# A change to a kernel

A Trainium2 kernel in raw Bass. Each change is traced through the code before it is run; then its result is given, and at the end why.

## The inputs

From the reference program:

~~~python
D_MODEL = 1024
BATCH = 1
SEQ = 512
DEPTH = 2
DEC_BATCH = 8
DEC_SEQ = 16
PAST_LEN = 1024
CHUNK = 64
N_EVEN = (DEPTH + 1) // 2
N_ODD = DEPTH // 2
H_A = 4
DK_A = 64
DV_A = 128
R_A = 16
GATE_NORM_A = 16.0
A_QK = H_A * DK_A
A_V = H_A * DV_A
H_B = 8
D_B = 64
B_W = H_B * D_B
BAND_CHUNKS = 8
WIN_B = BAND_CHUNKS * CHUNK
MAX_REL = 128
H_C = 16
D_C = 64
C_W = H_C * D_C
Q_BLOCK = 128
FOX_BIAS_INIT = 2.0
D_FF = 2816
EPS = 1e-6
E_IN = 2 * A_QK + 2 * A_V + R_A + 3 * B_W
O_IN = 3 * C_W + H_C
kernel_name = "hybrid_streaming_gla_band_fox_macaron"
_drawn_inputs = setup_inputs
def setup_inputs(seed: int = 0) -> dict:
    key = jax.random.key(seed)
    ks = iter(jax.random.split(key, 32))
    def nrm(shape, scale):
        return jax.random.normal(next(ks), shape, jnp.float32) * scale
    lb = min(WIN_B, PAST_LEN)
    return {
        "x_prompt": nrm((BATCH, SEQ, D_MODEL), 1.0),
        "x_sample": nrm((DEC_BATCH, DEC_SEQ, D_MODEL), 1.0),
        "state_gla": nrm((N_EVEN, DEC_BATCH, H_A, DK_A, DV_A), 0.5),
        "cache_band_k": nrm((N_EVEN, DEC_BATCH, lb, H_B, D_B), 1.0),
        "cache_band_v": nrm((N_EVEN, DEC_BATCH, lb, H_B, D_B), 1.0),
        "cache_fox_k": nrm((N_ODD, DEC_BATCH, PAST_LEN, H_C, D_C), 1.0),
        "cache_fox_v": nrm((N_ODD, DEC_BATCH, PAST_LEN, H_C, D_C), 1.0),
        "cache_fox_logf": jax.nn.log_sigmoid(FOX_BIAS_INIT + nrm((N_ODD, DEC_BATCH, PAST_LEN, H_C), 1.0)),
        "norm_g": 1.0 + nrm((DEPTH, 3, D_MODEL), 0.05),
        "ffn_w_gu": nrm((DEPTH, 2, D_MODEL, 2 * D_FF), D_MODEL ** -0.5),
        "ffn_w_down": nrm((DEPTH, 2, D_FF, D_MODEL), D_FF ** -0.5),
        "even_w_in": nrm((N_EVEN, D_MODEL, E_IN), D_MODEL ** -0.5),
        "gla_w_alpha_up": nrm((N_EVEN, R_A, A_QK), R_A ** -0.5),
        "gla_b_alpha": nrm((N_EVEN, A_QK), 0.1),
        "gla_norm_g": 1.0 + nrm((N_EVEN, DV_A), 0.05),
        "band_rel_bias": nrm((N_EVEN, H_B, 2 * MAX_REL + 1), 0.5),
        "even_w_out": nrm((N_EVEN, A_V + B_W, D_MODEL), (A_V + B_W) ** -0.5),
        "odd_w_in": nrm((N_ODD, D_MODEL, O_IN), D_MODEL ** -0.5),
        "fox_b_f": FOX_BIAS_INIT + nrm((N_ODD, H_C), 0.1),
        "odd_w_out": nrm((N_ODD, C_W, D_MODEL), C_W ** -0.5),
        "final_norm_g": 1.0 + nrm((D_MODEL,), 0.05),
    }
def setup_inputs(seed=0):
    import zlib
    import numpy as np
    out = dict(_drawn_inputs(seed))
    spreads = {}
    factors = {}
    for name, (base, spread) in spreads.items():
        noise = np.random.default_rng([zlib.crc32(name.encode()), seed]).standard_normal(out[name].shape)
        drawn = base * np.exp(spread * noise) if base else spread * noise
        out[name] = __import__('jax').numpy.asarray(drawn.astype(out[name].dtype))
    for name, factor in factors.items():
        out[name] = (out[name] * factor).astype(out[name].dtype)
    return out
~~~

## The kernel

This version passes the check below. Parts that the changes do not touch are left out, as marked.

~~~python
import numpy as np
import concourse.bass as bass
from concourse import mybir
from contextlib import ExitStack
F32 = mybir.dt.float32
F32R = mybir.dt.float32r
BF16 = mybir.dt.bfloat16
I32 = mybir.dt.int32
ALU = mybir.AluOpType
ACT = mybir.ActivationFunctionType
P = 128
D_MODEL, SEQ, DEC_BATCH, DEC_SEQ, PAST = 1024, 512, 8, 16, 1024
T = SEQ + DEC_BATCH * DEC_SEQ
TT = T // P
# ... lines 15 to 17 left out
FF_A = 12
FF_B = D_FF // P - FF_A
CHUNK, WIN = 64, 512
H_A, DK, DV = 4, 64, 128
# ... lines 22 to 49 left out
def trunk_program(nc, ins, outs):
# ... lines 51 to 62 left out
    def place(name, shape, dt, at):
        return nc.alloc_sbuf_tensor_at(name, shape, dt, offset=at)
# ... lines 65 to 84 left out
    ident = const("ident", [P, P])
    ones = const("ones", [P, P])
    mean_model = const("mean_model", [P, 1])
    mean_head = const("mean_head", [P, 1])
    gains = const("gains", [P, (NORMS + 1) * KT])
    keep16 = const("keep16", [P, P])
# ... lines 91 to 96 left out
    rs = [const(f"rs{i}", [P, 20]) for i in range(4)]
# ... lines 98 to 108 left out
    keep64 = const("keep64", [P, P])
    own_rows = const("own_rows", [P, DEC_BATCH])
    w_alpha = const("w_alpha", [R_A + 1, H_A * DK])
    head_gain = const("head_gain", [P, 1])
    chunk_last = const("chunk_last", [P, 2, 16])
    at_e = (c_at[0] + 63) // 64 * 64
    end = nc.sbuf_usable_end
    tile_b = T * 4
    inv_rms = place("inv_rms", [P, T], F32, at_e + 7 * tile_b)
    qa = place("qa", [P, 2, T], F32, at_h)
    ka = place("ka", [P, 2, T], F32, at_h + 2 * tile_b)
    ag = place("ag", [P, 4, T], F32, at_h + 4 * tile_b)
    va = place("va", [P, TT, 512], F32, at_h + 8 * tile_b)
    qb = place("qb", [P, 4, T], F32, at_h + 12 * tile_b)
    kb = place("kb", [P, 4, T], F32, at_h + 16 * tile_b)
    vb = place("vb", [P, TT, 512], F32, at_h + 20 * tile_b)
    ls_tmp = place("ls_tmp", [P, TT * 256], F32, at_g)
    decay = place("decay", [P, 2, T], F32, at_g)
    o_head = place("o_head", [P, H_A, T], F32, at_g)
# ... lines 128 to 137 stand in the diff
    att = place("att", [P, TT, 512], F32, at_xn)
    k_own = place("k_own", [P, DEC_BATCH, 256], F32, at_xn + 10240)
    s_hist = place("s_hist", [P, 9, 2, P], F32, at_xn + 18432)
    k_tok = place("k_tok", [P, TT, 256], F32, at_g + 2 * tile_b)
    s_dec = place("s_dec", [P, DEC_BATCH, 2, P], F32, at_xn + 32768)
    RING = 5
    kv_ring = [place(f"kv_ring{r}", [P, 4, 512], F32, at_w + r * SLAB * 4) for r in range(RING)]
    p_s = place("p_s", [P, 2, 2, SEQ], F32, at_w + RING * SLAB * 4)
    def attention_tiles(tag, at_prompt, at_sample, cols):
        t = {}
        t["p_bias"] = place(tag + "_p_bias", [P, 2, 2, SEQ], F32, at_prompt)
        t["p_pt"] = place(tag + "_p_pt", [P, 2, 2, SEQ], F32, at_prompt + 8192)
        t["s_pt"] = place(tag + "_s_pt", [P, cols], F32, at_prompt + 16384)
        assert at_prompt + 16384 + cols * 4 <= end
        t["s_s"] = [place(f"{tag}_s_s{u}", [P, cols], F32, at_sample + u * cols * 4) for u in range(2)]
# ... lines 153 to 156 left out
    band_tiles = attention_tiles("band", at_e, at_g, WIN + P)
    fox_tiles = attention_tiles("fox", at_dead, at_g, PAST + P)
    qc = place("qc", [P, KT, T], F32, at_hid[1])
    kc = place("kc", [P, KT, T], F32, at_hid[1] + KT * tile_b)
    vc = place("vc", [P, TT, D_MODEL], F32, at_hid[1] + 2 * KT * tile_b)
    clf = place("clf", [P, 8, P], F32, at_e)
    after_w = place("after_w", [P, 1024], F32, at_e + 4096)
    c_after = place("c_after", [P, 1024], F32, at_e + 8192)
    upto_w = place("upto_w", [P, SEQ], F32, at_e + 12288)
    lf_tok = place("lf_tok", [P, TT, H_C], F32, at_e + 14336)
    logit = place("logit", [H_C, T], F32, at_g)
    lf = place("lf", [H_C, T], F32, at_g + tile_b)
    lf_tmp = place("lf_tmp", [H_C, T], F32, at_g + 2 * tile_b)
    neg_f = place("neg_f", [H_C, T], F32, at_g + 3 * tile_b)
    ps = ctx.enter_context(nc.psum_tensor("ps", [P, 8, 512], F32))
    def unit_ap(u):
        return ps[:, 2 * u:2 * u + 2, 0:HALF]
    def flat(bank, n, cols):
        return ps[:, bank:bank + n, :].rearrange("p b c -> p (b c)")[:, 0:cols]
# ... lines 176 to 198 left out
    rs_step, diag_done = sem("rs_step"), sem("diag_done")
# ... lines 200 to 208 left out
    def load_slabs(sp, ph, kind, first, count, n0, fresh=0, given=0):
# ... lines 210 to 213 left out
        for s in range(given, fresh):
            src, width = slab_src(ph, kind, first + s)
            sp.dma_start(w_raw[:, (n0 + s) % 2, 0:width], src).then_inc(raw_loaded[(n0 + s) % 2], 16)
        with sp.Fori(fresh // 2, count // 2) as i:
            for u in range(2):
                one(first + 2 * i + u, n0 + 2 * i + u, (n0 + u) % 2)
# ... lines 220 to 224 left out
    def hi_next(i, step, u, n0, units_before, cols=SLAB):
# ... lines 226 to 229 left out
        nc.scalar.activation(w_hi[:, slot, 0:cols], w_raw[:, slot, 0:cols], ACT.Copy).then_inc(hi_done, 1)
    def lo_next(pool, n, slot, cols=SLAB):
        pool.wait_ge(hi_done, n + 1)
        nc.gpsimd.tensor_tensor(out=w_lo[:, slot, 0:cols], in0=w_raw[:, slot, 0:cols],
                                in1=w_hi[:, slot, 0:cols].bitcast(F32),
                                op=ALU.subtract).then_inc(lo_done, 1)
    def mm_tile(unit, slot, tile0, kts, a_hi, a_lo, before_k=None):
        last = None
        for k in range(kts):
# ... lines 239 to 242 left out
            for t, (w_part, a_part) in enumerate(terms):
                for half in range(2):
                    last = nc.tensor.matmul(ps[:, 2 * unit + half, 0:HALF], w_part[:, slot, w:w + P],
# ... lines 246 to 250 left out
    RS_OPS = 2 + 3 * 3
    def rs_chain(dve, src, c0, cols, done0):
        ms, y, a, b = (t[:, c0:c0 + cols] for t in rs)
        nc.vector.tensor_scalar(out=ms, in0=src, scalar1=EPS, scalar2=None, op0=ALU.add).then_inc(rs_step, 1)
        dve.wait_ge(rs_step, done0 + 1)
        nc.vector.tensor_scalar(out=y.bitcast(I32), in0=ms.bitcast(I32), scalar1=-0.5, scalar2=RSQRT_SEED,
                                op0=ALU.mult, op1=ALU.add).then_inc(rs_step, 1)
        n = done0 + 2
        for _ in range(3):
            dve.wait_ge(rs_step, n)
            nc.vector.tensor_tensor(out=a, in0=y, in1=y, op=ALU.mult).then_inc(rs_step, 1)
            dve.wait_ge(rs_step, n + 1)
            nc.vector.scalar_tensor_tensor(out=b, in0=a, scalar=-0.5, in1=ms, op0=ALU.mult,
                                           op1=ALU.mult).then_inc(rs_step, 1)
            dve.wait_ge(rs_step, n + 2)
            nc.vector.scalar_tensor_tensor(out=y, in0=b, scalar=1.5, in1=y, op0=ALU.add,
                                           op1=ALU.mult).then_inc(rs_step, 1)
            n += 3
    RS_NORM0 = {}
    at = 0
    for r in range(NORMS + 1):
        RS_NORM0[r] = at
# ... lines 273 to 279 stand in the diff
        DIAG0[r] = at
        at += TT
        if r < len(PLAN) and PLAN[r]["kind"] == "even":
            DIAG0["gla"] = at
            at += TT * H_A
    def norm_stats(pe, r, q0):
# ... lines 286 to 290 left out
        bank = 2 * ((q0 + 1) % 4)
        for tt in range(TT):
            last = nc.tensor.matmul(ps[:, bank, tt:tt + 1], sq_sum[:, tt * P:(tt + 1) * P], mean_model[:, :],
                                    start=True, stop=True)
        last.then_inc(stats_ready, 1)
    def norm_spread(pe, r, q0):
        pe.wait_ge(diag_done, DIAG0[r] + TT)
        bank = 2 * ((q0 + 1) % 4)
        for tt in range(TT):
            last = nc.tensor.matmul(flat(bank, 2, T)[:, tt * P:(tt + 1) * P], ones[:, :],
                                    gate[:, 0, tt * P:(tt + 1) * P], start=True, stop=True)
        last.then_inc(unit_ready, 1)
    def norm_dve(dve, r, q0):
        bank = 2 * ((q0 + 1) % 4)
        dve.wait_ge(stats_ready, r + 1)
        rs_chain(dve, ps[:, bank, 0:TT], 0, TT, RS_NORM0[r])
        dve.wait_ge(rs_step, RS_NORM0[r] + RS_OPS)
        for tt in range(TT):
            nc.vector.tensor_scalar(out=gate[:, 0, tt * P:(tt + 1) * P], in0=ident[:, :],
                                    scalar1=rs[1][:, tt:tt + 1], scalar2=None,
                                    op0=ALU.mult).then_inc(diag_done, 1)
# ... lines 312 to 314 left out
        nc.vector.tensor_copy(inv_rms[:, :], flat(bank, 2, T)).then_inc(unit_free, 1)
        dve.wait_ge(unit_free, q0 + 1)
    def final_norm(dve, q0):
        norm_dve(dve, NORMS, q0)
        dve.wait_ge(unit_ready, q0 + 1)
        for k in range(KT):
            nc.vector.scalar_tensor_tensor(out=y_out[:, k, :], in0=x_res[:, k, :],
                                           scalar=gains[:, NORMS * KT + k:NORMS * KT + k + 1],
                                           in1=flat(2 * ((q0 + 1) % 4), 2, T), op0=ALU.mult,
                                           op1=ALU.mult).then_inc(y_done, 1)
    def split_dve(dve, r, m, k0, side):
        hi, lo = xn[side]
        g_col = gains[:, r * KT + m:r * KT + m + 1] if isinstance(m, int) else gains[:, bass.ds(m + r * KT, 1)]
        nc.vector.tensor_scalar(out=row_of(hi, m), in0=row_of(x_res, m), scalar1=g_col, scalar2=None,
                                op0=ALU.mult).then_inc(xn_hi_done, 1)
        dve.wait_ge(xn_hi_done, m + (k0 + 1))
        nc.vector.scalar_tensor_tensor(out=row_of(lo, m), in0=row_of(x_res, m), scalar=g_col,
                                       in1=row_of(hi, m).bitcast(F32), op0=ALU.mult,
                                       op1=ALU.subtract).then_inc(xn_lo_done, 1)
    def add_dve(dve, m, q, u, coef):
        dve.wait_ge(unit_ready, q + 1)
        nc.vector.scalar_tensor_tensor(out=tile_of(x_res, m), in0=unit_ap(u), scalar=coef, in1=tile_of(x_res, m),
                                       op0=ALU.mult, op1=ALU.add).then_inc(unit_free, 1)
    def acc_dve(dve, m, u, sq_base):
# ... lines 339 to 341 left out
        nc.vector.tensor_tensor(out=sq_sum[:, :], in0=sq_sum[:, :], in1=gate[:, u % 2, :],
                                op=ALU.add).then_inc(acc_done, 1)
    def sq_act(act, m, u, sq_base):
# ... lines 345 to 350 left out
        nc.scalar.activation(gate[:, u % 2, :], row_of(x_res, m), ACT.Square).then_inc(sq_done, 1)
# ... lines 352 to 407 left out
    def ffn_act(act, ph):
# ... lines 409 to 412 left out
        for kind, count, per, n0, q0 in ffn_segments(ph):
            if kind.startswith("up"):
                hb = h0 + (0 if kind == "up_a" else FF_A)
                def body(i, u, before):
# ... lines 417 to 421 left out
                    nc.scalar.activation(row_of(h_hi, s), prod[:, u, :], ACT.Copy).then_inc(h_hi_done, 1)
# ... lines 423 to 469 left out
    def ffn_dve(dve, ph):
# ... lines 471 to 473 left out
        for kind, count, per, n0, q0 in ffn_segments(ph):
            if kind.startswith("up"):
                hb = h0 + (0 if kind == "up_a" else FF_A)
                def body(s, u, g_unit, u_unit):
# ... lines 478 to 480 left out
                    nc.vector.tensor_tensor(out=halves(gate[:, u, :]), in0=unit_ap(g_unit % 4),
                                            in1=halves(inv_rms[:, :]), op=ALU.mult).then_inc(unit_free, 1)
                    dve.wait_ge(unit_ready, s * 2 + (q0 + 2))
                    nc.vector.tensor_tensor(out=halves(prod[:, u, :]), in0=unit_ap(u_unit % 4),
                                            in1=halves(inv_rms[:, :]), op=ALU.mult).then_inc(unit_free, 1)
                    dve.wait_ge(silu_done, s + (hb + 1))
                    dve.wait_ge(unit_free, s * 2 + (q0 + 2))
                    nc.vector.tensor_tensor(out=prod[:, u, :], in0=prod[:, u, :], in1=gate[:, u, :],
                                            op=ALU.mult).then_inc(prod_done, 1)
# ... lines 490 to 620 left out
    def proj_dve(dve, ph, small, fm_tiles, tok_dst, own):
# ... lines 622 to 634 left out
        for s in range(TOK_SLABS):
            dst = tok_dst(s)
            for tt in range(TT):
                dve.wait_ge(unit_ready, q0 + 4 * s + (1, 2, 4)[tt // 2])
                ins_ = nc.vector.tensor_scalar(out=dst[:, tt, :], in0=ps[:, (2 * q0 + tt) % 8, 0:256],
                                               scalar1=rs[1][:, tt:tt + 1], scalar2=None, op0=ALU.mult)
                if tt in (1, 3, 4):
                    ins_.then_inc(unit_free, 2 if tt == 4 else 1)
# ... lines 643 to 666 left out
    class Attention:
# ... lines 668 to 745 left out
        def load_sample_bias(self, sp, n):
            if n >= 2:
                sp.wait_ge(self.spt_ready, len(self.parts) * (n - 1))
            for cols, src in self.loads["sample_bias"](n):
                sp.dma_start(self.tiles["s_s"][n % 2][:, cols], src).then_inc(self.sbias_loaded[n % 2], 16)
# ... lines 751 to 769 left out
        def pe(self, pe):
# ... lines 771 to 773 left out
            def logits(i, it):
                g, n, cols = 8 * i + 2 * it, P * (it + 1), slice(it * P, (it + 1) * P)
                if g:
                    pe.wait_ge(self.max_step, g)
                for hh in range(2):
                    rows = slice(64 * hh, 64 * hh + 64)
# ... lines 780 to 796 left out
            def values(i, it):
# ... lines 798 to 800 left out
                for jt in range(it + 1):
                    for hh in range(2):
                        rows = slice(64 * hh, 64 * hh + 64)
# ... lines 804 to 853 left out
            def s_turn_out(n):
                pe.wait_ge(self.so_scaled, n + 1)
                nc.tensor.transpose(ps[:, 7, P:2 * P], s_o[:, :], ident[:, :]).then_inc(self.sot_ready, 1)
            self.run("pe", dict(S=logits, T=turn_probs, V=values, sS=s_logits, sT=s_turn_probs, sV=s_values,
                                sX=s_turn_out))
        def act(self, act, first_slab):
# ... lines 860 to 867 left out
            def copy_probs(i, l):
# ... lines 869 to 872 left out
                nc.scalar.activation(p_pt[:, hh, it % 2, 0:n], ps[:, 2, 0:n], ACT.Copy).then_inc(self.pt_copied, 1)
            def out_hi(i):
                act.wait_ge(self.o_ready, 4 * i + 4)
                nc.scalar.activation(self.o_hi[:, i + self.out0, 0:SEQ], ps[:, 3, 0:SEQ],
                                     ACT.Copy).then_inc(self.ot_hi, 1)
# ... lines 878 to 882 left out
            def s_copy_probs(n, part):
# ... lines 884 to 887 left out
                nc.scalar.activation(s_pt[:, t0 * P:(t0 + count) * P], ps[:, 4 + t0 // 4, 0:count * P],
                                     ACT.Copy).then_inc(self.spt_copied, 1)
            def s_out_hi(n):
                b, g = self.stream(n)
                act.wait_ge(self.sot_ready, n + 1)
                for hh in range(2):
                    nc.scalar.activation(self.out_ap(self.o_hi, b, g, hh), self.turned(hh),
                                         ACT.Copy).then_inc(self.sot_hi, 1)
            self.run("act", dict(E=exps, C=copy_probs, H=out_hi, sE=s_exps, sC=s_copy_probs, sH=s_out_hi,
                                 W=lambda i: first_slab()))
        def out_ap(self, t, b, g, hh):
            return t[64 * hh:64 * hh + 64, self.out0 + 4 * g:self.out0 + 4 * g + 4,
                     SEQ + b * DEC_SEQ:SEQ + (b + 1) * DEC_SEQ]
        def turned(self, hh):
            return ps[64 * hh:64 * hh + 64, 7, P:2 * P].rearrange("p (j h i) -> p j h i", j=4, h=2)[:, :, hh, :]
        def pool(self, pool):
            qz_s = self.tiles["qz_s"]
            pool.wait_ge(masks_cast, 5)
            def s_queries(n):
# ... lines 907 to 909 left out
                frames = self.q[:, 4 * g:4 * g + 4, SEQ + b * DEC_SEQ:SEQ + (b + 1) * DEC_SEQ]
                nc.gpsimd.tensor_tensor(out=qz_s[:, n % 2, :, :].rearrange("p j (h i) -> p j h i", h=2),
                                        in0=frames.unsqueeze(2).broadcast_to([P, 4, 2, DEC_SEQ]),
                                        in1=own_head[:, :].unsqueeze(1).unsqueeze(3).broadcast_to([P, 4, 2, DEC_SEQ]),
                                        op=ALU.mult).then_inc(self.sqz_done, 1)
            def scale_probs(i, l):
# ... lines 916 to 918 left out
                nc.gpsimd.tensor_scalar(out=tile, in0=tile, scalar1=row_inv[:, l:l + 1], scalar2=None,
                                        op0=ALU.mult).then_inc(self.scaled, 1)
            self.run("pool", dict(N=scale_probs, sQ=s_queries))
        def dve(self, dve):
            p_bias, s_s, s_o = (self.tiles[t] for t in ("p_bias", "s_s", "s_o"))
            def maxes(i, l):
# ... lines 925 to 932 left out
                nc.vector.tensor_tensor_reduce(out=p_s[:, hh, it % 2, 0:n], in0=p_bias[:, i % 2, hh, b0:b0 + n],
                                               in1=ps[:, hh, 0:n], scale=-1.0, scalar=-LOWEST, op0=ALU.add,
# ... lines 935 to 938 left out
            def out_lo(i):
                dve.wait_ge(self.ot_hi, i + 1)
                nc.vector.tensor_tensor(out=self.o_lo[:, i + self.out0, 0:SEQ], in0=ps[:, 3, 0:SEQ],
                                        in1=self.o_hi[:, i + self.out0, 0:SEQ].bitcast(F32),
                                        op=ALU.subtract).then_inc(self.ot_lo, 1)
            def s_maxes(n):
                cols, u = self.cached + P, n % 2
# ... lines 946 to 948 left out
                nc.vector.tensor_tensor_reduce(out=s_s[u][:, 0:cols], in0=s_s[u][:, 0:cols], in1=flat(4, 3, cols),
                                               scale=-1.0, scalar=-LOWEST, op0=ALU.add, op1=ALU.min,
                                               accum_out=s_neg_max[:, u:u + 1]).then_inc(self.smax_step, 1)
            def s_scale_out(n):
# ... lines 953 to 957 left out
                nc.vector.tensor_scalar(out=s_o[:, :], in0=ps[:, 7, 0:P], scalar1=s_row_inv[:, u:u + 1],
                                        scalar2=None, op0=ALU.mult).then_inc(self.so_scaled, 1)
# ... lines 960 to 971 left out
    p_bias_dram = nc.dram_tensor("p_bias_dram", (H_C, PB_COPIES, SEQ), F32, kind="Internal").ap()
    s_bias_dram = nc.dram_tensor("s_bias_dram", (P, DEC_SEQ, PAST + P), F32, kind="Internal").ap()
# ... lines 974 to 978 left out
    fox = Attention(
        "fox", H_C // 2, PAST, qc, kc, vc, 0, xn[1], True, FOX_ORDER, fox_tiles,
        dict(keys=lambda n, ch: ins["fox_kc"][n % 2, n // 2, :, 4 * ch:4 * ch + 4, :],
             values=lambda n, ch: ins["fox_vc"][n % 2, n // 2, :, 4 * ch:4 * ch + 4, :],
                 prompt_bias=lambda i, hh: p_bias_dram[2 * i + hh].unsqueeze(1).broadcast_to([PB_COPIES, P // PB_COPIES, SEQ]),
             bias_cols=lambda it: 0,
             sample_bias=lambda n: [(slice(0, PAST + P),
                                     s_bias_dram[8 * n:8 * n + 8].rearrange("h i c -> (h i) c"))]))
    g = lambda name: sem("gla_" + name)
    g_ls, g_loga, g_exp, g_last, g_dec = (g(n) for n in ("ls", "loga", "exp", "last", "dec"))
    g_qk, g_kown, g_att, g_attm = (g(n) for n in ("qk", "kown", "att", "attm"))
    g_kv, g_s, g_sd, g_o, g_oc, g_sq, g_stat = (g(n) for n in ("kv", "s", "sd", "o", "oc", "sq", "stat"))
# ... lines 991 to 997 stand in the diff
        unit = lambda n: flat(2 * ((q + n) % 4), 2, 1024)
        if s == 2:
            for tt in range(TT):
                if tt in (0, 4):
                    pe.wait_ge(unit_free, q - 3 + tt // 4)
                last = nc.tensor.matmul(unit(tt // 4)[:, tt % 4 * 256:(tt % 4 + 1) * 256], ar[:, tt * P:(tt + 1) * P],
# ... lines 1004 to 1006 left out
        elif s == 4:
            pe.wait_ge(g_loga, 1)
            for ft in range(2):
                pe.wait_ge(unit_free, q - 3 + ft)
                for tt in range(TT):
                    last = nc.tensor.matmul(unit(ft)[:, tt * P:(tt + 1) * P],
                                            log_a[:, tt * 256 + ft * P:tt * 256 + (ft + 1) * P],
# ... lines 1014 to 1020 stand in the diff
                for ft in range(2):
                    c0 = tt % 4 * 256 + ft * P
                    last = nc.tensor.transpose(unit(tt // 4)[:, c0:c0 + P], ka[:, ft, tt * P:(tt + 1) * P],
# ... lines 1024 to 1107 stand in the diff
            nc.scalar.activation(ls_tmp[:, :], log_a[:, :], ACT.Abs).then_inc(g_ls, 1)
            act.wait_ge(g_ls, 1)
            nc.scalar.activation(ls_tmp[:, :], ls_tmp[:, :], ACT.Exp, scale=-1.0).then_inc(g_ls, 1)
            act.wait_ge(g_ls, 2)
            nc.scalar.activation(ls_tmp[:, :], ls_tmp[:, :], ACT.Ln, bias=1.0).then_inc(g_ls, 1)
        elif s == 4:
            act.wait_ge(unit_free, fm_unit(ph, 4) + 8)
            nc.scalar.activation(e_cum[:, :, :], decay[:, :, :], ACT.Exp).then_inc(g_exp, 1)
            nc.scalar.activation(k_in[:, :, :], decay[:, :, :], ACT.Exp, scale=-1.0).then_inc(g_exp, 1)
        elif s == 5:
            act.wait_ge(g_dec, 4)
            nc.scalar.activation(decay[:, :, :], decay[:, :, :], ACT.Exp, scale=-1.0).then_inc(g_exp, 1)
# ... lines 1120 to 1135 stand in the diff
    def gla_among_dve(dve, ph, j):
        def take_units(s, copies):
            q = fm_unit(ph, s) + 2 * s - 2
            for n, (dst, cols) in enumerate(copies):
                dve.wait_ge(unit_ready, q + n + 1)
                nc.vector.tensor_copy(dst, flat(2 * ((q + n) % 4), 2, cols)).then_inc(unit_free, 1)
        spans = ((0, SEQ, CHUNK, 0), (SEQ, T, DEC_SEQ, 8))
        if j == 4:
            take_units(2, ((log_a[:, 0:1024], 1024), (log_a[:, 1024:1280], 256)))
        elif j == 6:
# ... lines 1146 to 1148 left out
        elif j == 8:
# ... lines 1150 to 1156 left out
        elif j == 9:
            dve.wait_ge(g_last, 4)
            dve.wait_ge(g_exp, 2)
            for ft in range(2):
                for lo, hi, n, at_ in spans:
                    nc.vector.tensor_tensor(
                        out=decay[:, ft, lo:hi].rearrange("p (c i) -> p c i", i=n),
                        in0=decay[:, ft, lo:hi].rearrange("p (c i) -> p c i", i=n),
# ... lines 1165 to 1184 stand in the diff
            turned = k_tok[:, :, :].rearrange("p t c -> p (t c)")
            take_units(IN_SLABS, ((turned[:, 0:1024], 1024), (turned[:, 1024:1280], 256)))
# ... lines 1187 to 1226 stand in the diff
                dve.wait_ge(g_on, 2 * h)
# ... lines 1228 to 1258 stand in the diff
        pool.wait_ge(p_state_stored, 16)
        for h in range(H_A):
            pool.wait_ge(g_ohi, h + 1)
            nc.gpsimd.tensor_tensor(out=xn[0][1][:, h, :], in0=o_head[:, h, :], in1=xn[0][0][:, h, :].bitcast(F32),
                                    op=ALU.subtract).then_inc(g_olo, 1)
    f_ls, f_lf, f_loaded, f_scratch = (sem("fgate_" + n) for n in ("ls", "lf", "loaded", "scratch"))
    def fgate_pe(pe, ph, s):
        n = OWN_UNITS["odd"].get(s, 0)
        q = fm_unit(ph, s) + 2 * s - n
        bank = lambda k: 2 * ((q + k) % 4)
        if s == 4:
            pe.wait_ge(unit_free, q - 3)
            pe.wait_ge(f_lf, 1)
            for tt in range(TT):
                last = nc.tensor.transpose(ps[:, bank(0), tt * H_C:(tt + 1) * H_C], lf[:, tt * P:(tt + 1) * P],
                                           ident[0:H_C, 0:H_C])
            last.then_inc(unit_ready, 1)
        elif s == 6:
# ... lines 1277 to 1279 left out
            for tt in range(TT - 1):
                nc.tensor.matmul(ps[0:H_C, b, tt * P:SEQ], lf_tok[:, tt, :], upto_w[:, 0:SEQ - tt * P],
                                 start=tt == 0, stop=tt == TT - 2)
            nc.tensor.matmul(ps[0:H_C, b + 1, 0:P], lf_tok[:, TT - 1, :], keep16[:, :], start=True,
# ... lines 1284 to 1286 left out
            for t in range(7, -1, -1):
                for half in ((0, 1) if t >= 4 else (0,)):
                    j0 = 512 * half
                    n_keys = min(512, P * (t + 1) - j0)
                    c0 = 896 - P * t + j0
                    last = nc.tensor.matmul(ps[:, b + half, 0:n_keys], clf[:, t, :], after_w[:, c0:c0 + n_keys],
# ... lines 1293 to 1302 left out
    def fgate_dve(dve, ph, j):
# ... lines 1304 to 1307 left out
        elif j == 8:
            q = fm_unit(ph, 4) + 8 - 1
            dve.wait_ge(unit_ready, q + 1)
            nc.vector.tensor_copy(lf_tok[:, :, :].rearrange("p t h -> p (t h)"),
                                  ps[:, 2 * (q % 4), 0:TT * H_C]).then_inc(unit_free, 1)
        elif j == 12:
            q = fm_unit(ph, 6) + 12 - 2
            dve.wait_ge(unit_ready, q + 1)
            nc.vector.tensor_scalar(out=neg_f[:, :], in0=flat(2 * (q % 4), 2, T)[0:H_C], scalar1=-1.0, scalar2=None,
                                    op0=ALU.mult).then_inc(unit_free, 1)
            dve.wait_ge(unit_ready, q + 2)
            nc.vector.tensor_copy(c_after[:, :], flat(2 * ((q + 1) % 4), 2, PAST)).then_inc(unit_free, 1)
    EVEN = next(ph for ph in PLAN if ph["kind"] == "even")
    ODD = next(ph for ph in PLAN if ph["kind"] == "odd")
    consts = [(ident, "ident"), (ones, "ones"), (mean_model, "mean_model"), (mean_head, "mean_head"),
              (cum64, "cum64"), (cum16, "cum16"), (keep64, "keep64"), (keep16, "keep16"),
# ... lines 1324 to 1327 left out
    def _(sp):
# ... lines 1329 to 1337 left out
        for ph in PLAN:
            if ph["kind"] == "ffn":
                for kind, count, per, n0, q0 in ffn_segments(ph):
                    first = FF_A if kind == "up_b" else 0
                    load_slabs(sp, ph, kind, first, count, n0, fresh=2 if n0 == 0 else 0, given=1 if n0 == 0 else 0)
# ... lines 1343 to 1346 left out
            if ph["kind"] == "odd":
# ... lines 1348 to 1353 left out
                sp.dma_start(p_bias_dram, neg_f[:, 0:SEQ].unsqueeze(1).broadcast_to([H_C, PB_COPIES, SEQ])
                             ).then_inc(f_scratch, 16)
                for b in range(DEC_BATCH):
                    sp.dma_start(s_bias_dram[b * H_C:(b + 1) * H_C, :, PAST:],
                                 neg_f[:, SEQ:].unsqueeze(1).broadcast_to([H_C, DEC_SEQ, P])).then_inc(f_scratch, 16)
                half = DEC_SEQ // 2
                repeated = c_after[:, :].unsqueeze(1).broadcast_to([P, half, PAST])
# ... lines 1361 to 1366 left out
                sp.wait_ge(f_scratch, 16 * (3 + DEC_BATCH))
# ... lines 1368 to 1374 left out
            if ph["kind"] == "even":
                sp.wait_ge(unit_free, m["out"][1])
                sp.dma_start(s_dec[:, :, :, :], ins["state"]).then_inc(s_dec_loaded, 16)
                for n in (0, 1):
                    band.load_keys(sp, n)
                band.load_values(sp, 0, 0)
                band.load_keys(sp, 2)
# ... lines 1382 to 1390 stand in the diff
                band.first_slabs_space(sp)
            else:
                sp.wait_ge(unit_free, m["out"][1])
                fox.load_keys(sp, 0)
                sp.dma_start(outs["fox_v"][:, :, early:], vc[:, :, early:]).then_inc(kv_odd_stored, 16)
                fox.load_keys(sp, 1)
# ... lines 1397 to 1409 left out
    def _(pool):
# ... lines 1411 to 1418 left out
        for ph in PLAN:
            if ph["kind"] == "ffn":
                ffn_pool(pool, ph)
            else:
                proj_pool(pool, ph)
                if ph["kind"] == "even":
                    gla_pool(pool, ph)
                    pool.wait_ge(g_olo, H_A)
                    pool.wait_ge(s_state_stored, 16)
                    band.pool(pool)
                else:
                    pool.wait_ge(unit_free, mix_at(ph)["out"][1])
                    pool.wait_ge(f_scratch, 16 * (3 + DEC_BATCH))
# ... lines 1432 to 1435 left out
    def _(act):
        act.wait_ge(half_loaded, 16)
        nc.scalar.activation(w_hi[:, 0, 0:SLAB // 2], w_raw[:, 0, 0:SLAB // 2], ACT.Copy).then_inc(half_hi, 1)
        act.wait_ge(raw_loaded[0], 16)
        nc.scalar.activation(w_hi[:, 0, SLAB // 2:], w_raw[:, 0, SLAB // 2:], ACT.Copy).then_inc(hi_done, 1)
        for k in range(KT):
            act.wait_ge(x_loaded[k // 2], 16)
            nc.scalar.activation(first_squares[:, k, :], x_res[:, k, :], ACT.Square).then_inc(sq_done, 1)
        for ph in PLAN:
            if ph["kind"] == "ffn":
                ffn_act(act, ph)
            elif ph["kind"] == "even":
# ... lines 1448 to 1452 left out
            else:
                proj_act(act, ph, lambda s: fgate_act(act, ph, s))
                act.wait_ge(unit_free, mix_at(ph)["out"][1])
                act.wait_ge(f_scratch, 16 * (3 + DEC_BATCH))
# ... lines 1457 to 1461 left out
    def _(dve):
# ... lines 1463 to 1467 left out
        for k in range(KT):
            dve.wait_ge(sq_done, k + 1)
            dve.wait_ge(acc_done, k + 1)
            nc.vector.tensor_tensor(out=sq_sum[:, :], in0=sq_sum[:, :], in1=first_squares[:, k, :],
                                    op=ALU.add).then_inc(acc_done, 1)
        dve.wait_ge(consts_loaded, 16 * len(consts))
        nc.vector.tensor_copy(ident_b[:, :], ident[:, :]).then_inc(masks_cast, 1)
# ... lines 1475 to 1480 left out
        for ph in PLAN:
            if ph["kind"] == "ffn":
                ffn_dve(dve, ph)
            elif ph["kind"] == "even":
                nc.vector.memset(ar[:, :], 1.0).then_inc(g_ar, 1)
                def take_ar(unit):
                    dve.wait_ge(g_ar, 1)
                    nc.vector.tensor_tensor(out=halves(ar[0:R_A, :]), in0=unit_ap(unit)[0:R_A],
                                            in1=halves(inv_rms[0:R_A, :]), op=ALU.mult).then_inc(unit_free, 1)
# ... lines 1490 to 1496 left out
                dve.wait_ge(g_olo, H_A)
# ... lines 1498 to 1501 left out
            else:
                def take_logits(unit):
                    nc.vector.tensor_tensor(out=halves(logit[:, :]), in0=unit_ap(unit)[0:H_C],
                                            in1=halves(inv_rms[0:H_C, :]), op=ALU.mult).then_inc(unit_free, 1)
                    dve.wait_ge(unit_free, ph["unit"] + 2)
                    nc.vector.tensor_scalar(out=logit[:, :], in0=logit[:, :], scalar1=bias_f[:, 0:1], scalar2=None,
                                            op0=ALU.add).then_inc(logit_done, 1)
# ... lines 1509 to 1511 left out
                dve.wait_ge(f_scratch, 16 * (3 + DEC_BATCH))
# ... lines 1513 to 1518 left out
    def _(pe):
        for ph in PLAN:
            if ph["kind"] == "ffn":
                ffn_pe(pe, ph)
            elif ph["kind"] == "even":
# ... lines 1524 to 1526 left out
                pe.wait_ge(g_olo, H_A)
# ... lines 1528 to 1634 left out
~~~

## The check

Each version is built for the chip and then run in the instruction-level simulator with its race detector on. The run must end, and the outputs must be finite and agree with the reference within bounds. A version can fail by a data race, a semaphore race, a deadlock, NaN or inf, wrong values, a read of memory that it has not written, or a refusal by the build. The simulator fills memory that was never written with NaN and refuses most reads of bytes that still belong to an earlier tile.

## Change 1, to the kernel above

~~~diff
--- before.py
+++ after.py
@@ -128,10 +128,9 @@
     ar = place("ar", [R_A + 1, T], F32, at_e)
     log_a = place("log_a", [P, TT * 256], F32, at_e + tile_b)
     e_cum = place("e_cum", [P, 2, T], F32, at_e + 3 * tile_b)
-    qa1 = place("qa1", [P, 2, T], F32, at_e + tile_b)
     k_in = place("k_in", [P, 2, T], F32, at_e + 5 * tile_b)
     assert at_e + 7 * tile_b <= end
-    sq_head = place("sq_head", [P, T], F32, at_e)
+    sq_head = [place(f"sq_head{u}", [P, T], F32, at_e + u * tile_b) for u in range(2)]
     diag_a = place("diag_a", [P, 2, TT, P], F32, at_e + 5 * tile_b)
     o_tmp = place("o_tmp", [P, T], F32, at_e + 7 * tile_b)
     assert at_e + 8 * tile_b <= end
@@ -273,7 +272,7 @@
         at += RS_OPS
         if r < len(PLAN) and PLAN[r]["kind"] == "even":
             RS_NORM0["gla"] = at
-            at += RS_OPS * H_A
+            at += RS_OPS * 2
     DIAG0 = {}
     at = 0
     for r in range(NORMS + 1):
@@ -991,7 +990,6 @@
     g_r, g_on, g_sg, g_ohi, g_olo, g_ar = (g(n) for n in ("r", "on", "sg", "ohi", "olo", "ar"))
     s_dec_loaded, p_state_stored, s_state_stored = sem("s_dec_loaded"), sem("p_state_stored"), sem("s_state_stored")
     kv_even_stored, kv_odd_stored, logf_stored = sem("kv_even_stored"), sem("kv_odd_stored"), sem("logf_stored")
-    q_head = (qa, qa1)
     head_rows = [slice(64 * (h % 2), 64 * (h % 2) + 64) for h in range(H_A)]
     def gla_among_pe(pe, ph, s):
         q = fm_unit(ph, s) + 2 * s - 2
@@ -1014,7 +1012,7 @@
                                             (cum16 if tt == TT - 1 else cum64)[:, :], start=True, stop=True)
                 last.then_inc(unit_ready, 1)
         elif s == IN_SLABS:
-            pe.wait_ge(g_qk, 6)
+            pe.wait_ge(g_qk, 3)
             for tt in range(TT):
                 if tt in (0, 4):
                     pe.wait_ge(unit_free, q - 3 + tt // 4)
@@ -1024,84 +1022,94 @@
                                                ident[:, :])
                 if tt in (3, 4):
                     last.then_inc(unit_ready, 1)
+    def head_psum(h):
+        return flat((2, 4, 0, 6)[h], 2, T)
+    def pair_stats(pair):
+        return ps[:, (5, 7)[pair], 256:256 + 2 * TT]
+    def chunk_kv(c):
+        c0 = c // 2 % 2 * 256
+        return ps[:, c % 2, c0:c0 + 256].rearrange("p (a v) -> p a v", a=2)
+    def pair_att(tt):
+        c0 = tt % 2 * 256
+        return ps[:, 2:8, c0:c0 + 256].rearrange("p (r b) (a c) -> p r b a c", r=2, a=2)[:, :, tt // 2, :, :]
+    def stream_kv(b):
+        return ps[:, 2 + b // 2, b % 2 * 256:b % 2 * 256 + 256].rearrange("p (a v) -> p a v", a=2)
     def gla_pe(pe, ph):
         m = mix_at(ph)
         pe.wait_ge(unit_free, m["out"][1])
         for tt in range(TT):
             for h in range(H_A):
                 cols = slice(tt * P, (tt + 1) * P)
-                last = nc.tensor.matmul(ps[:, 3 + tt, h * P:(h + 1) * P], k_in[:, h // 2, cols],
-                                        q_head[h % 2][:, h // 2, cols], start=True, stop=True)
+                last = nc.tensor.matmul(pair_att(tt)[:, h % 2, h // 2, :], k_in[head_rows[h], h // 2, cols],
+                                        qa[head_rows[h], h // 2, cols], start=True, stop=True)
             last.then_inc(g_att, 1)
         for c in range(SEQ // CHUNK):
             rows = slice(64 * (c % 2), 64 * (c % 2) + 64)
-            if c >= 2:
-                pe.wait_ge(g_s, 4 * (c - 1))
-            for pair in range(2):
-                last = nc.tensor.matmul(ps[:, c % 2, pair * 256:(pair + 1) * 256],
-                                        k_tok[rows, c // 2, pair * P:(pair + 1) * P],
-                                        va[rows, c // 2, pair * 256:(pair + 1) * 256], start=True, stop=True)
+            if c >= 4:
+                pe.wait_ge(g_s, 2 * (c - 3))
+            for h in range(H_A):
+                last = nc.tensor.matmul(chunk_kv(c)[head_rows[h], h // 2, :],
+                                        k_tok[rows, c // 2, h * DK:(h + 1) * DK],
+                                        va[rows, c // 2, h * P:(h + 1) * P], start=True, stop=True)
             last.then_inc(g_kv, 1)
         pe.wait_ge(g_attm, TT)
-        pe.wait_ge(g_s, 4 * (SEQ // CHUNK))
+        pe.wait_ge(g_s, 2 * (SEQ // CHUNK))
         pe.wait_ge(s_dec_loaded, 16)
-        def head_out(h):
-            q, pair = q_head[h % 2], h // 2
-            o = flat(2 + 2 * (h % 2), 2, T)
-            if h >= 2:
-                pe.wait_ge(g_oc, h - 1)
+        def pair_out(pair):
+            heads = (2 * pair, 2 * pair + 1)
             for tt in range(TT):
-                nc.tensor.matmul(o[:, tt * P:(tt + 1) * P], va[:, tt, h * P:(h + 1) * P],
-                                 att[:, tt, h * P:(h + 1) * P], start=True, stop=False)
+                for h in heads:
+                    nc.tensor.matmul(head_psum(h)[:, tt * P:(tt + 1) * P], va[:, tt, h * P:(h + 1) * P],
+                                     att[:, tt, h * P:(h + 1) * P], start=True, stop=False)
                 if tt < TT - 1:
                     for c in (2 * tt, 2 * tt + 1):
                         if c:
                             cols = slice(c * CHUNK, (c + 1) * CHUNK)
-                            last = nc.tensor.matmul(o[:, cols], s_hist[:, c, pair, :], q[:, pair, cols],
-                                                    start=False, stop=c % 2 == 1)
+                            for h in heads:
+                                nc.tensor.matmul(head_psum(h)[:, cols], s_hist[head_rows[h], c, pair, :],
+                                                 qa[head_rows[h], pair, cols], start=False, stop=c % 2 == 1)
                 else:
                     for b in range(DEC_BATCH):
                         cols = slice(SEQ + b * DEC_SEQ, SEQ + (b + 1) * DEC_SEQ)
-                        last = nc.tensor.matmul(o[:, cols], s_dec[:, b, pair, :], q[:, pair, cols],
-                                                start=False, stop=b == DEC_BATCH - 1)
+                        for h in heads:
+                            last = nc.tensor.matmul(head_psum(h)[:, cols], s_dec[head_rows[h], b, pair, :],
+                                                    qa[head_rows[h], pair, cols], start=False,
+                                                    stop=b == DEC_BATCH - 1)
             last.then_inc(g_o, 1)
-        def head_stat(h):
-            pe.wait_ge(g_sq, h + 1)
-            for tt in range(TT):
-                last = nc.tensor.matmul(ps[:, 6, h * TT + tt:h * TT + tt + 1], sq_head[:, tt * P:(tt + 1) * P],
-                                        mean_head[:, :], start=True, stop=True)
-            last.then_inc(g_stat, 1)
+        def pair_stat(pair):
+            pe.wait_ge(g_oc, 2 * pair + 2)
+            for h in (2 * pair, 2 * pair + 1):
+                pe.wait_ge(g_sq, h + 1)
+                for tt in range(TT):
+                    last = nc.tensor.matmul(pair_stats(pair)[:, h % 2 * TT + tt:h % 2 * TT + tt + 1],
+                                            sq_head[h % 2][:, tt * P:(tt + 1) * P], mean_head[:, :], start=True,
+                                            stop=True)
+                last.then_inc(g_stat, 1)
         def head_spread(h):
             pe.wait_ge(diag_done, DIAG0["gla"] + TT * (h + 1))
-            if h:
-                pe.wait_ge(g_on, 2 * h - 1)
             for tt in range(TT):
-                last = nc.tensor.matmul(flat(0, 2, T)[:, tt * P:(tt + 1) * P], ones[:, :], diag_a[:, h % 2, tt, :],
+                last = nc.tensor.matmul(head_psum(h)[:, tt * P:(tt + 1) * P], ones[:, :], diag_a[:, h % 2, tt, :],
                                         start=True, stop=True)
             last.then_inc(g_r, 1)
-        head_out(0)
-        head_out(1)
-        head_stat(0)
-        head_out(2)
+        def streams_kv(first):
+            pe.wait_ge(g_kown, 1)
+            for b in range(first, first + 4):
+                for h in range(H_A):
+                    last = nc.tensor.matmul(stream_kv(b)[head_rows[h], h // 2, :], k_own[:, b, h * DK:(h + 1) * DK],
+                                            va[:, TT - 1, h * P:(h + 1) * P], start=True, stop=True)
+                last.then_inc(g_kv, 1)
+        pair_out(0)
+        pair_out(1)
+        pair_stat(0)
         head_spread(0)
-        head_stat(1)
-        head_out(3)
         head_spread(1)
-        head_stat(2)
-        pe.wait_ge(g_kown, 1)
-        pe.wait_ge(g_oc, 3)
-        for b in range(DEC_BATCH):
-            if b >= 2:
-                pe.wait_ge(g_sd, 4 * (b - 1))
-            for pair in range(2):
-                last = nc.tensor.matmul(ps[:, 2 + b % 2, pair * 256:(pair + 1) * 256],
-                                        k_own[:, b, pair * P:(pair + 1) * P],
-                                        va[:, TT - 1, pair * 256:(pair + 1) * 256], start=True, stop=True)
-            last.then_inc(g_kv, 1)
-            if b == 3:
-                head_stat(3)
-                head_spread(2)
+        pair_stat(1)
+        pe.wait_ge(g_on, 2)
+        streams_kv(0)
+        head_spread(2)
         head_spread(3)
+        pe.wait_ge(g_on, 4)
+        streams_kv(4)
     def gla_among_act(act, ph, s):
         if s == 2:
             act.wait_ge(unit_free, fm_unit(ph, 2) + 4)
@@ -1120,16 +1128,18 @@
         elif s == 6:
             nc.scalar.activation(ag[:, :, :], ag[:, :, :], ACT.Silu).then_inc(g_sg, 1)
     def gla_act(act, ph):
-        for h in range(H_A):
-            act.wait_ge(g_o, h + 1)
-            if h == 2:
+        for pair in range(2):
+            heads = (2 * pair, 2 * pair + 1)
+            act.wait_ge(g_o, pair + 1)
+            if pair:
                 act.wait_ge(g_kown, 1)
-            nc.scalar.activation(o_head[:, h, :], flat(2 + 2 * (h % 2), 2, T), ACT.Copy).then_inc(g_oc, 1)
-            act.wait_ge(g_oc, h + 1)
-            if h:
-                act.wait_ge(g_stat, h)
-            nc.scalar.activation(sq_head[:, :], o_head[:, h, :], ACT.Square).then_inc(g_sq, 1)
-        act.wait_ge(g_o, H_A)
+            for h in heads:
+                nc.scalar.activation(o_head[:, h, :], head_psum(h), ACT.Copy).then_inc(g_oc, 1)
+            for h in heads:
+                act.wait_ge(g_oc, h + 1)
+                if pair:
+                    act.wait_ge(g_stat, h - 1)
+                nc.scalar.activation(sq_head[h % 2][:, :], o_head[:, h, :], ACT.Square).then_inc(g_sq, 1)
         for h in range(H_A):
             act.wait_ge(g_on, 2 * h + 2)
             nc.scalar.activation(xn[0][0][:, h, :], o_head[:, h, :], ACT.Copy).then_inc(g_ohi, 1)
@@ -1165,20 +1175,14 @@
                         in1=chunk_last[:, ft, at_:at_ + 8].unsqueeze(2).broadcast_to([P, 8, n]),
                         op=ALU.subtract).then_inc(g_dec, 1)
         elif j == 10:
-            nc.vector.tensor_tensor(out=qa1[64:P, :, :], in0=qa[64:P, :, :], in1=e_cum[64:P, :, :],
+            nc.vector.tensor_tensor(out=qa[:, :, :], in0=qa[:, :, :], in1=e_cum[:, :, :],
                                     op=ALU.mult).then_inc(g_qk, 1)
-            nc.vector.tensor_tensor(out=qa[0:64, :, :], in0=qa[0:64, :, :], in1=e_cum[0:64, :, :],
-                                    op=ALU.mult).then_inc(g_qk, 1)
-        elif j == 11:
-            nc.vector.memset(qa1[0:64, :, :], 0.0).then_inc(g_qk, 1)
-            dve.wait_ge(g_qk, 1)
-            nc.vector.memset(qa[64:P, :, :], 0.0).then_inc(g_qk, 1)
         elif j == 12:
             nc.vector.tensor_tensor(out=k_in[:, :, :], in0=k_in[:, :, :], in1=ka[:, :, :],
                                     op=ALU.mult).then_inc(g_qk, 1)
         elif j == 13:
             dve.wait_ge(g_exp, 3)
-            dve.wait_ge(g_qk, 5)
+            dve.wait_ge(g_qk, 2)
             nc.vector.tensor_tensor(out=ka[:, :, :], in0=ka[:, :, :], in1=decay[:, :, :],
                                     op=ALU.mult).then_inc(g_qk, 1)
         elif j == 2 * IN_SLABS:
@@ -1187,40 +1191,38 @@
     def gla_dve(dve, ph):
         for tt in range(TT):
             dve.wait_ge(g_att, tt + 1)
-            keep = (keep16 if tt == TT - 1 else keep64)[:, :].unsqueeze(1).broadcast_to([P, H_A, P])
-            nc.vector.tensor_tensor(out=att[:, tt, :].rearrange("p (h c) -> p h c", h=H_A),
-                                    in0=ps[:, 3 + tt, :].rearrange("p (h c) -> p h c", h=H_A), in1=keep,
-                                    op=ALU.mult).then_inc(g_attm, 1)
+            keep = (keep16 if tt == TT - 1 else keep64)[:, :].unsqueeze(1).unsqueeze(1).broadcast_to([P, 2, 2, P])
+            nc.vector.tensor_tensor(out=att[:, tt, :].rearrange("p (a r c) -> p r a c", a=2, r=2), in0=pair_att(tt),
+                                    in1=keep, op=ALU.mult).then_inc(g_attm, 1)
         for c in range(SEQ // CHUNK):
             dve.wait_ge(g_kv, c + 1)
             if c:
-                dve.wait_ge(g_s, 4 * c)
-            for h in range(H_A):
-                rows, pair = head_rows[h], h // 2
-                kv = ps[rows, c % 2, pair * 256 + (h % 2) * P:pair * 256 + (h % 2 + 1) * P]
+                dve.wait_ge(g_s, 2 * c)
+            for pair in range(2):
+                kv = chunk_kv(c)[:, pair, :]
                 if c == 0:
-                    ins_ = nc.vector.tensor_copy(s_hist[rows, 1, pair, :], kv)
+                    ins_ = nc.vector.tensor_copy(s_hist[:, 1, pair, :], kv)
                 else:
                     col = (c + 1) * CHUNK - 1
-                    ins_ = nc.vector.scalar_tensor_tensor(out=s_hist[rows, c + 1, pair, :],
-                                                          in0=s_hist[rows, c, pair, :],
-                                                          scalar=e_cum[rows, pair, col:col + 1], in1=kv,
+                    ins_ = nc.vector.scalar_tensor_tensor(out=s_hist[:, c + 1, pair, :], in0=s_hist[:, c, pair, :],
+                                                          scalar=e_cum[:, pair, col:col + 1], in1=kv,
                                                           op0=ALU.mult, op1=ALU.add)
                 ins_.then_inc(g_s, 1)
         dve.wait_ge(unit_free, mix_at(ph)["out"][1])
         nc.vector.tensor_tensor(out=k_own[:, :, :], in0=k_tok[:, TT - 1, :].unsqueeze(1).broadcast_to([P, DEC_BATCH, 256]),
                                 in1=own_rows[:, :].unsqueeze(2).broadcast_to([P, DEC_BATCH, 256]),
                                 op=ALU.mult).then_inc(g_kown, 1)
-        def head_norm(h):
-            dve.wait_ge(g_stat, h + 1)
-            rs_chain(dve, ps[:, 6, h * TT:(h + 1) * TT], h * TT, TT, RS_NORM0["gla"] + h * RS_OPS)
-            dve.wait_ge(rs_step, RS_NORM0["gla"] + (h + 1) * RS_OPS)
-            if h >= 2:
-                dve.wait_ge(g_r, h - 1)
-            for tt in range(TT):
-                nc.vector.tensor_scalar(out=diag_a[:, h % 2, tt, :], in0=ident[:, :],
-                                        scalar1=rs[1][:, h * TT + tt:h * TT + tt + 1], scalar2=None,
-                                        op0=ALU.mult).then_inc(diag_done, 1)
+        def pair_norm(pair):
+            dve.wait_ge(g_stat, 2 * pair + 2)
+            rs_chain(dve, pair_stats(pair), pair * 2 * TT, 2 * TT, RS_NORM0["gla"] + pair * RS_OPS)
+            dve.wait_ge(rs_step, RS_NORM0["gla"] + (pair + 1) * RS_OPS)
+            if pair:
+                dve.wait_ge(g_r, 2)
+            for h in (2 * pair, 2 * pair + 1):
+                for tt in range(TT):
+                    nc.vector.tensor_scalar(out=diag_a[:, h % 2, tt, :], in0=ident[:, :],
+                                            scalar1=rs[1][:, h * TT + tt:h * TT + tt + 1], scalar2=None,
+                                            op0=ALU.mult).then_inc(diag_done, 1)
         def head_gated(h):
             dve.wait_ge(g_r, h + 1)
             if h:
@@ -1228,31 +1230,25 @@
             else:
                 dve.wait_ge(g_sg, 1)
             nc.vector.scalar_tensor_tensor(out=o_tmp[:, :], in0=o_head[:, h, :], scalar=head_gain[:, 0:1],
-                                           in1=flat(0, 2, T), op0=ALU.mult, op1=ALU.mult).then_inc(g_on, 1)
+                                           in1=head_psum(h), op0=ALU.mult, op1=ALU.mult).then_inc(g_on, 1)
             dve.wait_ge(g_on, 2 * h + 1)
             nc.vector.tensor_tensor(out=o_head[:, h, :], in0=o_tmp[:, :], in1=ag[:, h, :],
                                     op=ALU.mult).then_inc(g_on, 1)
         def stream_states(b):
             dve.wait_ge(g_kv, SEQ // CHUNK + b + 1)
-            for h in range(H_A):
-                rows, pair = head_rows[h], h // 2
-                col = SEQ + (b + 1) * DEC_SEQ - 1
+            col = SEQ + (b + 1) * DEC_SEQ - 1
+            for pair in range(2):
                 nc.vector.scalar_tensor_tensor(
-                    out=s_dec[rows, b, pair, :], in0=s_dec[rows, b, pair, :], scalar=e_cum[rows, pair, col:col + 1],
-                    in1=ps[rows, 2 + b % 2, pair * 256 + (h % 2) * P:pair * 256 + (h % 2 + 1) * P],
-                    op0=ALU.mult, op1=ALU.add).then_inc(g_sd, 1)
-        head_norm(0)
-        head_norm(1)
+                    out=s_dec[:, b, pair, :], in0=s_dec[:, b, pair, :], scalar=e_cum[:, pair, col:col + 1],
+                    in1=stream_kv(b)[:, pair, :], op0=ALU.mult, op1=ALU.add).then_inc(g_sd, 1)
+        pair_norm(0)
         head_gated(0)
-        head_norm(2)
         head_gated(1)
-        for b in range(3):
+        pair_norm(1)
+        for b in range(4):
             stream_states(b)
         head_gated(2)
-        for b in range(3, 6):
-            stream_states(b)
-        head_norm(3)
-        for b in range(6, DEC_BATCH):
+        for b in range(4, DEC_BATCH):
             stream_states(b)
         head_gated(3)
     def gla_pool(pool, ph):
@@ -1382,9 +1378,9 @@
                 band.load_values(sp, 1, 0)
                 sp.dma_start(outs["band_k"], kb[:, :, :]).then_inc(kv_even_stored, 16)
                 sp.dma_start(outs["band_v"], vb[:, :, :]).then_inc(kv_even_stored, 16)
-                sp.wait_ge(g_s, 4 * (SEQ // CHUNK))
+                sp.wait_ge(g_s, 2 * (SEQ // CHUNK))
                 sp.dma_start(outs["p_state"], s_hist[:, SEQ // CHUNK, :, :]).then_inc(p_state_stored, 16)
-                sp.wait_ge(g_sd, 4 * DEC_BATCH)
+                sp.wait_ge(g_sd, 2 * DEC_BATCH)
                 sp.dma_start(outs["s_state"], s_dec[:, :, :, :]).then_inc(s_state_stored, 16)
                 sp.wait_ge(g_olo, H_A)
                 band.sp(sp, keys_given=3, values_given=2)
~~~

### Trace

1. The diff, hunk by hunk.
- `qa1` goes; `sq_head` becomes two tiles at `at_e` and `at_e + tile_b`.
- `rs_step` budget for "gla": `RS_OPS * 2`.
- `q_head` goes; the transposes wait `g_qk` 3.
- New PSUM maps: `head_psum` (banks 2-3, 4-5, 0-1, 6-7), `pair_stats` (banks 5, 7, columns 256:266), `chunk_kv` (banks 0, 1), `pair_att` (banks 2..7), `stream_kv` (banks 2..5).
- `gla_pe`: 64-row operands through `head_rows`, heads in pairs, new waits.
- `gla_act`, `gla_dve`: per pair.
- `gla_among_dve`: one full multiply of `qa`, the j == 11 memsets go.
- SP waits `g_s` 16, `g_sd` 16.

2. Counts. T = 640, TT = 5, `tile_b` = 2560.
`g_qk`: j = 10, 12, 13 give 1, 2, 3. The wait at j = 13 is 2, the PE wait is 3; both name the same producers as before. The removed j == 11 block held only `wait_ge(g_qk, 1)` for its own memset.
`g_s`: 2 per chunk, 16 in all. `g_sd`: 2 per stream, 16. `rs_step`: two chains of 11, matching `RS_OPS * 2`. `diag_done`: 2 × 2 × 5 = 20 = `TT * H_A`. `rs` columns 0:10 and 10:20 fit [P, 20]. Every wait is reachable.

3. `pair_att`. With r = 2 over six banks, the bank is 2 + 3r + tt//2. Even heads (rows 0:64) write banks 2, 2, 3, 3, 4 for tt = 0..4; odd heads (rows 64:128) write banks 5, 5, 6, 6, 7. Do two row tiles share a bank? No: the sets are disjoint. `lhsT` and `rhs` both start at partition 0 or both at 64, which is legal. The DVE view "p (a r c) -> p r a c" gives h = 2a + r, the order `pair_out` reads from `att`.

4. Does DVE read these banks while PE writes them? PE runs `for tt in range(TT)` with the single wait `unit_free` before the loop and none inside.
- tt = 0: c0 = 0, banks 2 and 5, columns 0:256; the last matmul raises `g_att` to 1.
- tt = 1: c0 = 256, `tt // 2` = 0, banks 2 and 5 again, columns 256:512, all 128 partitions.
DVE: `dve.wait_ge(g_att, tt + 1)` with tt = 0 passes at 1, then `tensor_tensor(... in0=pair_att(tt) ...)` reads banks 2 and 5, columns 0:256, all partitions. That read is ordered after the tt = 0 matmuls only. The four tt = 1 matmuls wait on no `g_attm` count; the first `pe.wait_ge(g_attm, TT)` stands after the chunk loop. The read does not wait for `g_att` 2 either. The old code wrote `ps[:, 3 + tt, ...]`, one bank per tt, so the reader of tt and the writer of tt + 1 never met in a bank. The Trainium skill, PSUM — Partial Sum Buffer, states that two engines on one bank and quadrant at once collide even at disjoint columns, and that guards go by bank, not by address. The pair PE write (tt = 1) and DVE read (tt = 0) has no order in either direction. The same holds for tt = 3 against the read of tt = 2 in banks 3 and 6. tt = 4 has banks 4 and 7 alone. This is a bank conflict, present in the semaphore graph whatever the schedule.

5. `chunk_kv`. Bank c % 2, c0 = 0, 0, 256, 256, 0, 0, 256, 256 for c = 0..7. Row tile follows c % 2, so each bank keeps one row tile; heads differ by column tile and columns.
- Byte reuse: c = 4 waits `g_s` 2, the two reads of c = 0 (bank 0, 0:256). c = 7 waits 8, the reads of c = 3. Bytes are safe.
- Bank sharing: c = 2 writes bank 0, columns 256:512, with no wait, since `if c >= 4` is false. DVE reads c = 0 from bank 0 after `g_kv` 1. Unordered, same bank, all quadrants. Likewise c = 3 against c = 1, and c = 4 (wait 2) against the read of c = 2. The old wait `4 * (c - 1)` covered c − 2, the previous user of the bank. A second conflict of the kind in step 4.

6. `pair_out`. It follows `g_attm` 5, `g_s` 16 and `s_dec_loaded`, so banks 0..7 are free of readers. Pair 0 writes banks 2-3 (rows 0:64) and 4-5 (rows 64:128); pair 1 writes 0-1 and 6-7. ACT copies of pair 0 after `g_o` 1 touch banks 2..5 only. Flags: each tt's `start=True` clears its bank's bits and sets its own 128 columns, onto which the state matmuls add; finished columns keep their data. `s_hist[head_rows[h], c, pair, :]` for c ≥ 1 was written over all partitions by DVE. No NaN enters here.

7. Stats. `pair_stat(0)` waits `g_oc` 2, so the copy of head 1 out of banks 4-5 has finished before bank 5 is written. `pair_norm(0)` waits `g_stat` 2; the `head_spread(1)` write of bank 5 follows `diag_done`, which follows the chain. `sq_head[0]` is rewritten for h = 2 after `g_stat` 1, `sq_head[1]` after `g_stat` 2. `sq_head[1]` lies on `log_a` bytes, below `e_cum` at `at_e + 3 * tile_b`; its readers finished before the `unit_free` count PE waited on. `pair_stat(1)` writes bank 7 after `g_oc` 4. Closed by those waits.

8. Spread and streams. `head_spread(2)` writes banks 0-1, copied by `g_oc` 3, already covered. `streams_kv(0)` writes banks 2, 2, 3, 3 after `g_on` 2, past the head 0 read. `streams_kv(4)` writes banks 4, 4, 5, 5 after `g_on` 4. All `s_dec` reads by PE end with `g_o` 2, upstream of `g_kv` 9. Within `streams_kv`, b = 1 writes bank 2, columns 256:512, with no wait, while `stream_states(0)` may read bank 2 after `g_kv` 9. A third unordered bank pair, repeated for b = 3, 5, 7.

9. Deadlock? PE needs `g_on` 2 and 4, which DVE gives before `pair_norm(1)`; that needs `g_stat` 4 from `pair_stat(1)`, issued before those waits. `head_gated(2)` needs `g_r` 3, issued after `streams_kv(0)`. No cycle forms.

10. Weighing. Counts, values, operand rules and byte-level reuse hold. Three places put a PE write and a DVE read in one bank and quadrant with no order: `pair_att` (step 4), `chunk_kv` (step 5), `stream_kv` (step 8). The first met is the tt = 1 write of banks 2 and 5 against the tt = 0 read. The accesses touch disjoint bytes, so detection depends on the detector tracking banks; the check names bank conflicts among its races. The forecast is a data race reported at the `pair_att` loop.

Verdict before the run: it fails with a data race (chance of passing: 22 in 100).

### Result

The version failed with a data race.

~~~text
PsumBankConflict: PSUM bank conflict (core 0): DVE READ(ps) and the earlier PE WRITE(ps) both use PSUM bank 2, partitions 0-31, and nothing orders them: the earlier instruction is PE instruction #4516 and engine DVE is only synchronized with PE instructions through #4513.
Prior Instruction I-9317 :  PE Matmult out=[dt.float32@ps_set+1408:[[4096, 128], [1, 128]]] in=[dt.float32@qa_99_set+768:[[1280, 64], [1, 128]], dt.float32@k_in_112_set+768:[[1280, 64], [1, 128]]] start_tensor_calc=True stop_tensor_calc=True tile_size=(64, 128) tile_position=(0, 0) 
Current Instruction I-4517 : DVE TensorTensor wait:S[gla_att]>=1 out=[dt.float32@att_117_set:[[2560, 128], [128, 2], [256, 2], [1, 128]]] in=[dt.float32@ps_set+1024:[[4096, 128], [1536, 2], [1, 256]], dt.float32@keep64_93_set:[[128, 128], [0, 2], [0, 2], [1, 128]]] op=AluOpType.mult  update:S[gla_attm]++1
~~~

## Trying a fix

Step 4 found it: PE #4516 (`Matmult` I-9317, `ps_set+1408`) is the tt = 1, h = 2 write to bank 2; DVE I-4517 (`gla_att` >= 1, `ps_set+1024`) is synchronized only through #4513, tt = 0's last. Steps 5 and 8 name the same slip, mended here too.

~~~diff
--- before.py
+++ after.py
@@ -1046,6 +1046,6 @@
         for c in range(SEQ // CHUNK):
             rows = slice(64 * (c % 2), 64 * (c % 2) + 64)
-            if c >= 4:
-                pe.wait_ge(g_s, 2 * (c - 3))
+            if c >= 2:
+                pe.wait_ge(g_s, 2 * (c - 1))
             for h in range(H_A):
                 last = nc.tensor.matmul(chunk_kv(c)[head_rows[h], h // 2, :],
@@ -1191,5 +1191,5 @@
     def gla_dve(dve, ph):
         for tt in range(TT):
-            dve.wait_ge(g_att, tt + 1)
+            dve.wait_ge(g_att, min(tt + 2 - tt % 2, TT))
             keep = (keep16 if tt == TT - 1 else keep64)[:, :].unsqueeze(1).unsqueeze(1).broadcast_to([P, 2, 2, P])
             nc.vector.tensor_tensor(out=att[:, tt, :].rearrange("p (a r c) -> p r a c", a=2, r=2), in0=pair_att(tt),
@@ -1236,5 +1236,5 @@
                                     op=ALU.mult).then_inc(g_on, 1)
         def stream_states(b):
-            dve.wait_ge(g_kv, SEQ // CHUNK + b + 1)
+            dve.wait_ge(g_kv, SEQ // CHUNK + b + 2 - b % 2)
             col = SEQ + (b + 1) * DEC_SEQ - 1
             for pair in range(2):
~~~

The `g_att` waits become 2, 2, 4, 4, 5, so both tiles of a bank are written before DVE reads either. A chunk write waits for the read of c - 2, the bank's previous user. Stream waits are 10, 10, 12, 12, then 14, 14, 16, 16; each `streams_kv` call supplies its four, so no cycle forms. The remaining risk is a fault past the first message, such as the mixed 128-row and 64-row accumulation in `pair_out`. Chance of passing: 86 in 100.

The patched version passed the check.

The run confirms that no order is missing among the accesses it tracked; the patched version was not run on a chip. The patch cures the fault with real order between PE and DVE. It gives up overlap: each DVE read of a shared bank waits for both tiles or streams, and chunk c waits for the read of c - 2, so the column halves of `chunk_kv` allow no further run-ahead. The hunks for `chunk_kv` and `stream_kv` were not tested alone.

## Why change 1 failed

The Trainium skill, PSUM — Partial Sum Buffer, states that two engines on one bank and quadrant at once collide whatever the addresses, raising an error and corrupting reads. On a chip the harm comes when the two overlap. Order is therefore owed per bank and quadrant. Before the change each tt had its own bank, `ps[:, 3 + tt, ...]`; chunks and streams waited for the reads of the bank's previous user.

The trace in hindsight. Step 4 decided it. One clause of step 10 is false: the check as printed lists a data race among the failures but does not name bank conflicts. Step 6 is also wrong to give banks 2-3 rows 0:64 and banks 4-5 rows 64:128 without limit: that holds for the state matmuls only, since the matmuls of `va` with `att` take all 128 rows. The conflict does not turn on it.

The result settles the doubt of step 10: the detector tracks banks, not only bytes. The conflicts of steps 5 and 8 were not reported, since the message names one pair, the first met. The patched version has neither: a chunk write waits through `g_s` for the read of c - 2 in its bank, and `stream_states` waits for both streams of a bank. Whether each alone fails is not run.

Step 7's claim on the readers of `log_a` and step 2's reachability of the `rs_step` and `diag_done` waits rested partly on left-out lines.

To carry over. When a change packs two loop trips into halves of one PSUM bank, check that the reader's wait covers every matmul into that bank and quadrant, or that the next writer waits for the reader; disjoint columns do not separate two engines.
